# A change to a kernel

A Trainium2 kernel in Tile. Each change is traced through the code before it is run; then its result is given, and at the end why.

## The inputs

From the reference program:

~~~python
D_MODEL = 2048
BATCH = 1
SEQ = 256
DEPTH = 1
N_META = 16
EPS = 1e-6
M_HEADS = 4
M_WIDTH = D_MODEL // 2
M_HEAD_DIM = M_WIDTH // M_HEADS
M_GATES = 4 * M_HEADS
M_CHUNK = 64
M_CONV = 3
PAD_LOG_I = -30.0
D_HEADS = 8
D_V_DIM = (D_MODEL // 2) // D_HEADS
D_QK_DIM = D_V_DIM // 2
D_WIDTH = D_HEADS * D_V_DIM
D_QK_WIDTH = D_HEADS * 2 * D_QK_DIM
Q_BLOCK = 128
ROPE_THETA = 500000.0
ROPE_DIM = D_QK_DIM // 4
N_BRANCH = 2
IN_WIDTH = 4 * M_WIDTH + M_GATES + 2 * D_QK_WIDTH + D_WIDTH + N_BRANCH * D_MODEL
FFN_DIM = 11 * D_MODEL // 4
FFN_CONV = 3
kernel_name = "hybrid_mlstm_diffattn_gated_merge"
_first_inputs = setup_inputs
_narrow_inputs = setup_inputs
~~~

The reference program's inputs, by name, type and shape:

~~~text
x: float32 [1, 256, 2048]
meta_tokens: float32 [16, 2048]
norm1_g: float32 [1, 2048]
w_in: float32 [1, 2048, 11280]
mlstm_conv_w: float32 [1, 3, 2048]
mlstm_gate_bias: float32 [1, 16]
mlstm_norm_g: float32 [1, 1024]
lambda_q1: float32 [1, 64]
lambda_k1: float32 [1, 64]
lambda_q2: float32 [1, 64]
lambda_k2: float32 [1, 64]
diff_subln_g: float32 [1, 128]
w_branch_m: float32 [1, 1024, 2048]
w_branch_d: float32 [1, 1024, 2048]
w_out: float32 [1, 2048, 2048]
norm2_g: float32 [1, 2048]
w_up: float32 [1, 2048, 11264]
ffn_conv_w: float32 [1, 3, 11264]
w_down: float32 [1, 5632, 2048]
norm_f_g: float32 [2048]
~~~

## The kernel

This version passes the check below.

~~~python
from contextlib import ExitStack, contextmanager
from itertools import chain
import numpy as np
import concourse.bass as bass
import concourse.tile as tile
from concourse import mybir
from concourse._compat import with_exitstack
F32 = mybir.dt.float32
F32R = mybir.dt.float32r
AF = mybir.ActivationFunctionType
ALU = mybir.AluOpType
AX = mybir.AxisListType
PSUM = bass.MemoryType.PSUM
P = 128
D = 2048
SEQ = 256
NM = 16
L = SEQ + NM
EPS = 1e-6
LAM_INIT = 0.2
T0 = 14
NT = L - T0
FF = 5632
NEG = -1e30
ST = [(0, 16), (16, 128), (144, 128)]
C_ID, C_SEL, C_RC, C_RS, C_E = 0, 128, 640, 912, 1184
C_N = 1186
Q0, K0, V0, O0, G0 = 0, 1024, 2048, 3072, 4096
DQ0, DK0, DV0, GM0, GD0 = 4112, 5136, 6160, 7184, 9232
F0c, F1c, B2c, F2c, B0c, B1c, WN = 0, 260, 516, 774, 902, 904, 1034
def constants():
    c = np.zeros((P, C_N), np.float32)
    c[:, C_ID:C_ID + P] = np.eye(P)
    for i, first in enumerate((0, 8, 4, 12)):
        for h in range(4):
            c[[first + h, 16 + first + h], C_SEL + i * P + 32 * h] = 1.0
    inv = (500000.0 ** (-np.arange(0, 16, 2, dtype=np.float32) / np.float32(16))).astype(np.float32)
    ang = (np.arange(L, dtype=np.float32)[:, None] * inv[None, :]).astype(np.float32)
    cos, sin = np.cos(ang.astype(np.float64)).T, np.sin(ang.astype(np.float64)).T
    c[:, C_RC:C_RC + L] = 1.0
    for m in (0, 64):
        c[m:m + 8, C_RC:C_RC + L] = cos
        c[m + 8:m + 16, C_RC:C_RC + L] = cos
        c[m:m + 8, C_RS:C_RS + L] = -sin
        c[m + 8:m + 16, C_RS:C_RS + L] = sin
    c[0:16:2, C_E] = 1.0
    c[1:16:2, C_E + 1] = 1.0
    return c
@with_exitstack
def hybrid_layer(ctx, tc, x, meta, norm1_g, w_in, conv_w, gate_bias, mnorm_g, lq1, lk1, lq2, lk2,
                 subln_g, w_bm, w_bd, w_out, norm2_g, w_up, fconv_w, w_down, normf_g, cst, out):
    nc = tc.nc
    V, S, PE, G = nc.vector, nc.scalar, nc.tensor, nc.gpsimd
    x, w_in, conv_w, gate_bias, mnorm_g = x[0], w_in[0], conv_w[0], gate_bias[0], mnorm_g[0]
    norm1_g, norm2_g, subln_g = norm1_g[0], norm2_g[0], subln_g[0]
    w_bm, w_bd, w_out, w_up, fconv_w, w_down = w_bm[0], w_bd[0], w_out[0], w_up[0], fconv_w[0], w_down[0]
    out = out[0]
    const = ctx.enter_context(tc.tile_pool(name="const", bufs=1))
    units = ctx.enter_context(tc.tile_pool(name="units", bufs=48))
    wraw = ctx.enter_context(tc.tile_pool(name="wraw", bufs=6))
    wspl = ctx.enter_context(tc.tile_pool(name="wspl", bufs=4))
    vsm = ctx.enter_context(tc.tile_pool(name="vsm", bufs=2))
    tmp = ctx.enter_context(tc.tile_pool(name="tmp", bufs=8))
    tmp2 = ctx.enter_context(tc.tile_pool(name="tmp2", bufs=5))
    rbp = ctx.enter_context(tc.tile_pool(name="rbp", bufs=5))
    rbs = ctx.enter_context(tc.tile_pool(name="rbs", bufs=1))
    small = ctx.enter_context(tc.tile_pool(name="small", bufs=8))
    pacc = ctx.enter_context(tc.tile_pool(name="pacc", bufs=3, space=PSUM))
    pone = ctx.enter_context(tc.tile_pool(name="pone", bufs=1, space=PSUM))
    ptwo = ctx.enter_context(tc.tile_pool(name="ptwo", bufs=2, space=PSUM))
    def unit(shape, dtype=F32):
        return units.tile([P] + shape, dtype, tag="u", name="u")
    def pair(n):
        return unit([2, n], F32R), unit([2, n], F32R)
    def r1(n=NT, dtype=F32):
        return tmp.tile([P, n], dtype, tag="r1", name="r1")
    def t2(shape, dtype=F32):
        return tmp2.tile([P] + shape, dtype, tag="t2", name="t2")
    def sm(n):
        return small.tile([P, n], F32, tag=f"sm{n}", name=f"sm{n}")
    def acc():
        return pacc.tile([P, 512], F32, tag="acc", name="acc")
    def one():
        return pone.tile([P, 512], F32, tag="one", name="one")
    def two():
        return ptwo.tile([P, 2, 512], F32, tag="two", name="two")
    def low(out, src, hi):
        V.tensor_tensor(out=out, in0=src, in1=hi.bitcast(F32), op=ALU.subtract)
    @contextmanager
    def in_order():
        traced = nc.cur_bb.bb.instructions
        start, last = len(traced), {}
        yield
        for i in traced[start:]:
            if i.engine in last:
                behind(i, last[i.engine])
            last[i.engine] = i
    KIND = {AF.Exp: 0, AF.Ln: 0, AF.Silu: 1, AF.Sigmoid: 2}
    table, since = [None], []
    def behind(i, earlier):
        tc.add_manual_dep(i, earlier.name, mybir.DependencyInfo(
            mybir.DependencyClass.NoSync, mybir.DependencyReason.DATA), reason="in order")
    def activation(out, in_, func, **kw):
        k = KIND[func]
        if k != table[0]:
            before, since[:] = since[:], []
            table[0] = k
            if k == 0:
                first = S.preload_act_table_set("natural_log_exp_and_others").ins
                for i in before:
                    behind(first, i)
                before = [first]
                since.append(first)
            a = S.activation(out, in_, func, **kw)
            for j in before:
                behind(a.ins, j)
        else:
            a = S.activation(out, in_, func, **kw)
            behind(a.ins, since[0])
        since.append(a.ins)
        return a
    def split(hi, lo, src):
        S.copy(hi, src)
        low(lo, src, hi)
    def mul(o, a, b, eng=V):
        eng.tensor_tensor(out=o, in0=a, in1=b, op=ALU.mult)
    def add(o, a, b, eng=V):
        eng.tensor_tensor(out=o, in0=a, in1=b, op=ALU.add)
    def product(o, terms, first=True, last=True):
        ops = []
        for a, b in terms:
            ops += [(a[0], b[0])] + ([(a[0], b[1])] if len(b) > 1 else []) + ([(a[1], b[0])] if len(a) > 1 else [])
        for i, (p, q) in enumerate(ops):
            PE.matmul(o, p, q, start=first and i == 0, stop=last and i == len(ops) - 1)
    blocks = [(w_in, 16, Q0 + 256 * b, 256, 4) for b in range(1, 4)]
    blocks += [(w_in, 16, c0 + 256 * b, 256, 4) for c0 in (K0, V0, DQ0, DK0, DV0) for b in range(4)]
    blocks += [(w_in, 16, GM0 + 256 * b, 256, 4) for b in range(8)]
    blocks += [(w_in, 16, O0 + 256 * b, 256, 4) for b in range(4)]
    blocks += [(w_in, 16, GD0 + 256 * b, 256, 4) for b in range(8)]
    blocks += [(w, 8, 256 * b, 256, 4) for b in range(8) for w in (w_bm, w_bd)]
    blocks += [(w_out, 16, 256 * b, 256, 4) for b in range(8)]
    PARTS = [(0, 24, [(512 * n, 512) for n in range(4)]),
             (24, 20, [(512 * n, 512) for n in range(3)] + [(1536, 256), (1792, 256)])]
    for f0, nf, groups in PARTS:
        blocks += [(w_up, 16, c0 + P * f, 256, 4) for f in range(f0, f0 + nf, 2) for c0 in (0, FF)]
        blocks += [(w_down[P * f0:P * (f0 + nf)], nf, c0, n, 1024 // n) for c0, n in groups]
    QUERY0 = [(w_in, k, 4, Q0, 256) for k in range(0, 16, 4)]
    pieces = list(QUERY0)
    pieces += [(src, k, nk, c0, n) for src, kt, c0, n, nk in blocks for k in range(0, kt, nk)]
    KEEP = len(pieces) - 5
    raw, ready, used = [], [], [0]
    def load(upto):
        while len(raw) < min(upto, len(pieces)):
            src, k, nk, c0, n = pieces[len(raw)]
            r = wraw.tile([P, nk, n], F32, tag="raw", name="raw")
            nc.sync.dma_start(out=r, in_=src.rearrange("(k p) c -> p k c", p=P)[:, k:k + nk, c0:c0 + n])
            raw.append(r)
    def prepare(upto):
        while len(ready) < min(upto, len(pieces)):
            i = len(ready)
            load(i + 1)
            nk, n = pieces[i][2], pieces[i][4]
            if i < KEEP:
                hi = wspl.tile([P, nk, n], F32R, tag="hi", name="hi")
                lo = wspl.tile([P, nk, n], F32R, tag="lo", name="lo")
                split(hi, lo, raw[i])
                ready.append([(hi[:, k], lo[:, k]) for k in range(nk)])
            else:
                pairs = [pair(n) for _ in range(nk // 2)]
                for j, (hi, lo) in enumerate(pairs):
                    split(hi, lo, raw[i][:, 2 * j:2 * j + 2, :])
                ready.append([(hi[:, k], lo[:, k]) for hi, lo in pairs for k in range(2)])
            raw[i] = None
    def weights(ahead=3):
        i = used[0]
        used[0] += 1
        prepare(i + ahead)
        if ahead:
            load(i + 6)
        w, ready[i] = ready[i], None
        return w
    later = []
    def flush():
        todo, later[:] = later[:], []
        for f in todo:
            f()
    def gemm(src, kt, c0, ncols, xs, t0, nt, evac):
        nk = 1024 // ncols
        accs = [acc() for _ in range(ncols // P)]
        for k0 in range(0, kt, nk):
            assert pieces[used[0]] == (src, k0, nk, c0, ncols) or pieces[used[0]][1:] == (k0, nk, c0, ncols)
            w = weights()
            for ci, a in enumerate(accs):
                for k in range(k0, k0 + nk):
                    wk = [p[:, ci * P:(ci + 1) * P] for p in w[k - k0]]
                    xk = [p[:, k % 2, t0:t0 + nt] for p in xs[k // 2]]
                    product(a[:, :nt], [(wk, xk)], first=(k == 0), last=(k == kt - 1))
            flush()
            if k0 + nk == kt:
                for ci, a in enumerate(accs):
                    evac(ci, a[:, :nt])
            yield
    def run(g):
        for _ in g:
            pass
    def weave(front, back):
        for _ in front:
            next(back, None)
        run(back)
    table[0] = 0
    since.append(S.preload_act_table_set("natural_log_exp_and_others").ins)
    vec = lambda a: a.rearrange("(a b) -> a b", b=P)
    n1 = r1(P)
    nc.sync.dma_start(out=n1[0:16, :], in_=vec(norm1_g))
    xm = rbs.tile([P, D], F32, tag="w", name="xm")
    nc.sync.dma_start(out=xm[0:NM, :], in_=meta)
    graw = r1(256).rearrange("p (k c) -> p k c", k=16)
    nc.scalar.dma_start(out=graw, in_=w_in[:, G0:G0 + 16].rearrange("(k p) c -> p k c", p=P))
    xin = []
    for c in range(4):
        cols = slice(512 * c, 512 * (c + 1))
        xc = rbp.tile([P, 2, 512], F32, tag="rb", name="xc")
        nc.sync.dma_start(out=xc, in_=x.rearrange("(t p) c -> p t c", p=P)[:, :, cols])
        xin.append([xm[:, cols], xc[:, 0, :], xc[:, 1, :]])
        load(c + 1)
    ident = const.tile([P, P], F32, name="ident")
    G.memset(ident, 0.0)
    G.affine_select(out=ident, in_=ident, pattern=[[-1, P]], compare_op=ALU.not_equal, fill=1.0, base=0,
                    channel_multiplier=1)
    prm = r1(P)
    for k in range(3):
        nc.sync.dma_start(out=prm[16 * k:16 * k + 16, :], in_=vec(conv_w[k]))
    nc.sync.dma_start(out=prm[48:64, :], in_=vec(norm2_g))
    nc.sync.dma_start(out=prm[64:72, :], in_=vec(mnorm_g))
    nc.sync.dma_start(out=prm[72:73, :], in_=vec(subln_g))
    sel = t2([512])
    nc.sync.dma_start(out=sel[0:32], in_=cst[0:32, C_SEL:C_RC])
    rope = unit([2, L])
    nc.sync.dma_start(out=rope, in_=cst[:, C_RC:C_E].rearrange("p (a t) -> p a t", a=2))
    evod = const.tile([P, 2], F32, name="evod")
    nc.sync.dma_start(out=evod, in_=cst[:, C_E:C_N])
    gb = const.tile([P, 1], F32, name="gb")
    V.memset(gb, 0.0)
    nc.sync.dma_start(out=gb[0:16, :], in_=gate_bias.rearrange("(a b) -> a b", b=1))
    eps = const.tile([P, 1], F32, name="eps")
    V.memset(eps, EPS)
    onesr = const.tile([P, P], F32R, name="ones")
    V.memset(onesr.bitcast(F32), 1.0)
    ones = onesr.bitcast(F32)
    selr = const.tile([P, 224], F32R, name="selr")
    V.memset(selr.bitcast(F32), 0.0)
    V.memset(selr[:, 96:97].bitcast(F32), 1.0)
    def rsqrt(r, ss, n, work, bias=eps):
        a, t = work
        activation(r, ss, AF.Ln, bias=bias, scale=1.0 / n)
        activation(r, r, AF.Exp, scale=-0.5)
        V.tensor_scalar(out=a, in0=ss, scalar1=1.0 / n, scalar2=bias, op0=ALU.mult, op1=ALU.add)
        V.scalar_tensor_tensor(out=t, in0=r, scalar=-0.5, in1=r, op0=ALU.mult, op1=ALU.mult)
        mul(t, t, a)
        V.scalar_tensor_tensor(out=r, in0=t, scalar=1.5, in1=r, op0=ALU.add, op1=ALU.mult)
    n1gT = const.tile([P, 16], F32, name="n1gT")
    pt = one()
    PE.transpose(pt[:, 0:16], n1[0:16, :], ident[0:16, 0:16])
    V.tensor_copy(n1gT, pt[:, 0:16])
    us = [pair(L) for _ in range(8)]
    ssq = const.tile([P, 3, 4], F32, name="ssq")
    V.memset(ssq, 1.0)
    gq = [None, acc(), acc()]
    wg = unit([16, 32], F32R)
    rB = const.tile([P, L], F32, name="rB")
    def turn(f):
        pf = one() if f % 4 == 0 else acc() if f % 4 == 2 else two()[:, 0, :]
        for s, (t0, rows) in enumerate(ST):
            PE.transpose(pf[:, t0:t0 + rows], xin[f // 4][s][:rows, P * (f % 4):P * (f % 4 + 1)], ident[:rows, :rows])
        hi, lo = (u[:, f % 2, :] for u in us[f // 2])
        S.activation(hi, pf[:, 0:L], AF.Copy, scale=n1gT[:, f:f + 1])
        V.scalar_tensor_tensor(out=lo, in0=pf[:, 0:L], scalar=n1gT[:, f:f + 1], in1=hi.bitcast(F32),
                               op0=ALU.mult, op1=ALU.subtract)
    def square(eng, xt, so):
        sc = t2([512])[:xt.shape[0]]
        if eng is S:
            S.activation(sc, xt, AF.Square, accum_out=so)
        else:
            V.scalar_tensor_tensor(out=sc, in0=xt, scalar=1.0, in1=xt, op0=ALU.mult, op1=ALU.mult, accum_out=so)
    def squares(c):
        for s, eng in enumerate(SQ[c]):
            n = ST[s][1]
            square(eng, xin[c][s][:n, :], ssq[:n, s, c:c + 1])
    SQ = [(S, S, V), (V, S, V), (S, V, V), (V, S, V)]
    with in_order():
        turn(0)
        turn(1)
        prepare(1)
        turn(2)
        turn(3)
        for k in range(16):
            if k % 4 == 0:
                wq = weights(0)
            for ci in range(2):
                product(gq[1 + ci][:, :L], [([p[:, P * ci:P * (ci + 1)] for p in wq[k % 4]], [p[:, k % 2, :] for p in us[k // 2]])],
                        first=(k == 0), last=(k == 15))
            if k < 12:
                turn(k + 4)
            if k % 4 == 1:
                prepare(k // 4 + 2)
            if k in (2, 5, 8, 10):
                squares((2, 5, 8, 10).index(k))
            if k == 10:
                split(wg[:, :, 0:16], wg[:, :, 16:32], graw)
            if k == 11:
                st, ss = sm(3), sm(3)
                V.tensor_reduce(out=st, in_=ssq, axis=AX.X, op=ALU.add)
                rsqrt(ss, st, D, (sm(3), sm(3)))
                dg = [r1(P) for _ in range(3)]
                for s, (t0, rows) in enumerate(ST):
                    V.tensor_scalar(out=dg[s][:rows, :rows], in0=ident[:rows, :rows], scalar1=ss[:rows, s:s + 1],
                                    scalar2=None, op0=ALU.mult)
            if k in (12, 14):
                prepare(k // 2)
        gq[0] = two()[:, 0, :]
        product(gq[0][0:32, :L], [((wg[:, k],), [p[:, k % 2, :] for p in us[k // 2]]) for k in range(8)], last=False)
        pr = one()
        for s, (t0, rows) in enumerate(ST):
            PE.matmul(pr[:, t0:t0 + rows], ones[:rows, :], dg[s][:rows, :rows], start=True, stop=True)
        S.copy(rB, pr[:, 0:L])
        product(gq[0][0:32, :L], [((wg[:, k],), [p[:, k % 2, :] for p in us[k // 2]]) for k in range(8, 16)], first=False)
    prepare(8)
    rQ = rB[:, T0:L]
    pt = one()
    PE.transpose(pt[:, 0:73], prm[0:73, :], ident[0:73, 0:73])
    prmT = const.tile([P, 73], F32, name="prmT")
    V.tensor_copy(prmT, pt[:, 0:73])
    cw = lambda k, f: prmT[:, 16 * k + f:16 * k + f + 1]
    n2g, mng, slg = (lambda f: prmT[:, 48 + f:49 + f]), (lambda f: prmT[:, 64 + f:65 + f]), prmT[:, 72:73]
    slg8 = const.tile([P, 1], F32, name="slg8")
    V.tensor_scalar(out=slg8, in0=slg, scalar1=1.0 - LAM_INIT, scalar2=None, op0=ALU.mult)
    for i in range(2):
        mul(rope[:, i, :], rope[:, i, :], rB, G)
    qs, ks = [], []
    def conv_silu(dst, f, r, nt):
        hi, lo = pair(nt)
        dst.append((hi, lo))
        def evac(ci, a):
            j = f + ci
            u, c = r1(nt), r1(nt)
            mul(u, a, r)
            S.activation(c, u, AF.Copy, scale=cw(1, j))
            V.scalar_tensor_tensor(out=c[:, 1:nt], in0=u[:, 0:nt - 1], scalar=cw(0, j), in1=c[:, 1:nt],
                                   op0=ALU.mult, op1=ALU.add)
            V.scalar_tensor_tensor(out=c[:, 0:nt - 1], in0=u[:, 1:nt], scalar=cw(2, j), in1=c[:, 0:nt - 1],
                                   op0=ALU.mult, op1=ALU.add)
            activation(c, c, AF.Silu)
            split(hi[:, ci, :], lo[:, ci, :], c)
        return evac
    put = conv_silu(qs, 0, rQ, NT)
    for ci in range(2):
        put(ci, gq[1 + ci][:, T0:L])
    gsb = r1(L)
    mul(gsb[0:32], gq[0][0:32, 0:L], rB[0:32])
    S.activation(gsb[0:32], gsb[0:32], AF.Identity, bias=gb[0:32], scale=1.0)
    aT = const.tile([P, 2, 3, 4], F32, name="aT")
    m = unit([2, L])
    rows = rbp.tile([P, WN], F32, tag="rb", name="rows")
    def decay_terms():
        pli, plf = two(), two()
        for d in range(2):
            PE.matmul(pli[:, d, :L], sel[0:32, d * P:(d + 1) * P], gsb[0:32], start=True, stop=True)
            PE.matmul(plf[:, d, :L], sel[0:32, (2 + d) * P:(3 + d) * P], gsb[0:32], start=True, stop=True)
        li, lf, e, y, w = (unit([2, L]) for _ in range(5))
        S.copy(lf, plf[:, :, :L])
        S.copy(li, pli[:, :, :L])
        S.activation(e, lf, AF.Abs)
        activation(e, e, AF.Exp, scale=-1.0)
        yield
        V.tensor_scalar(out=y, in0=e, scalar1=1.0, scalar2=None, op0=ALU.add)
        V.tensor_scalar(out=w, in0=y, scalar1=1.0, scalar2=None, op0=ALU.subtract)
        V.tensor_tensor(out=e, in0=e, in1=w, op=ALU.subtract)
        activation(y, y, AF.Ln)
        activation(w, y, AF.Exp, scale=-1.0)
        yield
        mul(e, e, w)
        yield
        add(e, e, y)
        yield
        V.scalar_tensor_tensor(out=lf, in0=lf, scalar=0.0, in1=e, op0=ALU.min, op1=ALU.subtract)
        yield
        V.tensor_tensor_scan(out=m[:, 0, :], data0=lf[:, 0, :], data1=li[:, 0, :], initial=0.0, op0=ALU.add, op1=ALU.max)
        V.tensor_tensor_scan(out=m[:, 1, ::-1], data0=lf[:, 1, ::-1], data1=li[:, 1, ::-1], initial=0.0,
                             op0=ALU.add, op1=ALU.max)
        yield
        V.memset(rows[:, 258:260], 0.0)
        zero = unit([L])
        V.memset(zero, 0.0)
        acol = unit([2, L])
        for si, (s0, n) in enumerate(ST):
            cum = r1(L)
            V.tensor_tensor_scan(out=cum[:, s0:L], data0=lf[:, 0, s0:L], data1=zero[:, s0:L], initial=0.0,
                                 op0=ALU.add, op1=ALU.add)
            lo_t, at = max(s0, T0), (F0c, F1c, F2c)[si]
            V.tensor_tensor(out=rows[:, at:at + L - lo_t], in0=cum[:, lo_t:L], in1=m[:, 0, lo_t:L], op=ALU.subtract)
            V.tensor_tensor(out=acol[:, 0, s0:s0 + n], in0=li[:, 0, s0:s0 + n], in1=cum[:, s0:s0 + n], op=ALU.subtract)
            yield
            cum = r1(L)
            end, lo_c, at = s0 + n, min(s0, T0), (B0c, B1c, B2c)[si]
            rev = lambda a: a[:, lo_c:end][:, ::-1]
            V.tensor_tensor_scan(out=rev(cum), data0=rev(lf[:, 1, :]), data1=rev(zero), initial=0.0,
                                 op0=ALU.add, op1=ALU.add)
            V.tensor_tensor(out=rows[:, at:at + end - T0], in0=cum[:, T0:end], in1=m[:, 1, T0:end], op=ALU.subtract)
            V.tensor_tensor(out=acol[:, 1, s0:end], in0=li[:, 1, s0:end], in1=cum[:, s0:end], op=ALU.subtract)
            yield
        for d in range(2):
            pt = one()
            for si, (s0, n) in enumerate(ST):
                PE.transpose(pt[0:n, si * P:(si + 1) * P], acol[:, d, s0:s0 + n], ident)
            ptv = pt[:, 0:384].rearrange("p (s h q) -> p s h q", s=3, q=32)
            V.tensor_copy(aT[0:16, d, 0, :], ptv[0:16, 0, :, 0])
            V.tensor_copy(aT[:, d, 1:3, :], ptv[:, 1:3, :, 0])
            yield
    def keys():
        for b in range(4):
            yield from gemm(w_in, 16, K0 + 256 * b, 256, us, 0, L, conv_silu(ks, 8 + 2 * b, rB, L))
    def queries():
        for b in range(1, 4):
            yield from gemm(w_in, 16, Q0 + 256 * b, 256, us, T0, NT, conv_silu(qs, 2 * b, rQ, NT))
    weave(decay_terms(), chain(queries(), keys()))
    def values(c0, centred):
        v0 = [vsm.tile([P, 1024], F32R, tag="vsm", name="v0") for _ in range(2)]
        vs = []
        def put(b):
            v = pair(256)
            vs.append(([v0[0][0:16, 256 * b:256 * b + 256], v[0][:, 0, :], v[0][:, 1, :]],
                       [v0[1][0:16, 256 * b:256 * b + 256], v[1][:, 0, :], v[1][:, 1, :]]))
            vT = []
            def turn():
                pv = two()
                for ci in range(2):
                    for s in range(3):
                        s0 = ST[s][0]
                        PE.transpose(pv[:, ci, P * s:P * (s + 1)], vT[ci][:, s0:s0 + P], ident)
                pvs = pv[:, :, 0:384].rearrange("p c (s x) -> p s c x", s=3)
                if centred:
                    mu = sm(3)
                    V.tensor_reduce(out=mu, in_=pvs, axis=AX.XY, op=ALU.add)
                    V.tensor_scalar(out=mu, in0=mu, scalar1=-1.0 / 256, scalar2=None, op0=ALU.mult)
                for s in range(3):
                    n = ST[s][1]
                    ps = pvs[0:n, s]
                    hi, lo = (vs[b][i][s].rearrange("p (c x) -> p c x", c=2) for i in range(2))
                    if centred:
                        S.activation(hi, ps, AF.Identity, bias=mu[0:n, s:s + 1], scale=1.0)
                        V.scalar_tensor_tensor(out=lo, in0=ps, scalar=mu[0:n, s:s + 1], in1=hi.bitcast(F32),
                                               op0=ALU.add, op1=ALU.subtract)
                    else:
                        split(hi, lo, ps)
            def evac(ci, a):
                t = r1(L)
                vT.append(t)
                mul(t, a, rB)
                if ci == 1:
                    later.append(turn)
            return evac
        def all_():
            for b in range(4):
                yield from gemm(w_in, 16, c0 + 256 * b, 256, us, 0, L, put(b))
        return vs, all_()
    W, den = [], two()
    PARTS_W = [(F0c, 0, 0, 258), (F1c, 1, 2, 256), (F2c, 2, 130, 128)], [(B2c, 2, 0, 258), (B1c, 1, 0, 130), (B0c, 0, 0, 2)]
    def decays(h):
        FB = rbp.tile([P, WN], F32, tag="rb", name="FB")
        W.append(FB)
        G.partition_broadcast(FB, rows[32 * h:32 * h + 1, :])
        def mask(ap, n, base, cm):
            G.affine_select(out=ap, in_=ap, pattern=[[-cm, n]], compare_op=ALU.is_ge, fill=NEG, base=base,
                            channel_multiplier=cm)
        mask(FB[0:16, F0c:F0c + 2], 2, T0, -1)
        mask(FB[:, F1c:F1c + P], P, 0, -1)
        mask(FB[:, F2c:F2c + P], P, 0, -1)
        mask(FB[0:16, B0c:B0c + 2], 2, -T0, 1)
        mask(FB[:, B1c + 2:B1c + 130], P, 0, 1)
        mask(FB[:, B2c + 130:B2c + 258], P, 0, 1)
        for d, parts in enumerate(PARTS_W):
            for at, s, _, n in parts:
                ap = FB[0:ST[s][1], at:at + n]
                activation(ap, ap, AF.Exp, bias=aT[0:ST[s][1], d, s, h:h + 1], scale=1.0)
    def scores(h):
        FB = W[h]
        ps, p0 = two(), one()
        sc = [p0[:, 0:NT], ps[:, 0, 0:NT], ps[:, 1, 0:NT]]
        for s, (s0, n) in enumerate(ST):
            product(sc[s], [([t[:, c, s0:s0 + P] for t in ks[h]], [t[:, c, :] for t in qs[h]]) for c in range(2)])
        for parts in PARTS_W:
            for at, s, q, n in parts:
                r = ST[s][1]
                V.scalar_tensor_tensor(out=FB[0:r, at:at + n], in0=sc[s][0:r, q:q + n], scalar=1.0 / 16,
                                       in1=FB[0:r, at:at + n], op0=ALU.mult, op1=ALU.mult)
        hl = rbs.tile([P, 2, WN], F32R, tag="w", name="hl")
        hi, lo = hl[:, 0, :], hl[:, 1, :]
        split(hi, lo, FB)
        return hi, lo
    def sums(h, hl):
        for d, parts in enumerate(PARTS_W):
            for i, (at, s, q, n) in enumerate(parts):
                r = ST[s][1]
                product(den[:, d, q:q + n], [((selr[0:r, 96 - 32 * h:224 - 32 * h],), [t[0:r, at:at + n] for t in hl])],
                        first=(h == 0 and i == 0), last=(h == 3 and i == 2))
    en = unit([2, NT])
    def heads1():
        activation(en, m[:, :, T0:L], AF.Exp, scale=-1.0)
        decays(0)
        yield
        for h in range(4):
            if h < 3:
                decays(h + 1)
            hl = scores(h)
            yield
            yield
            yield
            sums(h, hl)
            yield
    vm, gen = values(V0, True)
    weave(heads1(), gen)
    hn = []
    def merged(h, rec):
        FB = W[h]
        rc = t2([2, NT])
        G.partition_broadcast(rc, rec[32 * h:32 * h + 1, :, :])
        for d, parts in enumerate(PARTS_W):
            for at, s, q, n in parts:
                r = ST[s][1]
                mul(FB[0:r, at:at + n], FB[0:r, at:at + n], rc[0:r, d, q:q + n], G)
        add(FB[0:16, F0c:F0c + 2], FB[0:16, F0c:F0c + 2], FB[0:16, B0c:B0c + 2])
        add(FB[:, F1c:F1c + P], FB[:, F1c:F1c + P], FB[:, B1c + 2:B1c + 130])
        V.tensor_copy(FB[:, F1c - 2:F1c], FB[:, B1c:B1c + 2])
        add(FB[:, B2c + 130:B2c + 258], FB[:, B2c + 130:B2c + 258], FB[:, F2c:F2c + P])
        hl = rbs.tile([P, 2, WN], F32R, tag="w", name="hl")
        hi, lo = hl[:, 0, :], hl[:, 1, :]
        split(hi[:, 0:774], lo[:, 0:774], FB[:, 0:774])
        return hi, lo
    def outputs(h, hl):
        num = two()
        for c in range(2):
            product(num[:, c, 0:NT], [([vm[h][i][s][:, P * c:P * (c + 1)] for i in range(2)],
                                       [t[0:ST[s][1], 258 * s:258 * s + 258] for t in hl]) for s in range(3)])
        sq, hi, lo = t2([2, NT]), t2([2, NT], F32R), t2([2, NT], F32R)
        S.activation(sq, num[:, :, 0:NT], AF.Square)
        S.copy(hi, sq)
        G.tensor_tensor(out=lo, in0=sq, in1=hi.bitcast(F32), op=ALU.subtract)
        return num, hi, lo
    def normed(h, num, hi, lo):
        var = one()[:, 0:NT]
        product(var, [((onesr,), (hi[:, c, :], lo[:, c, :])) for c in range(2)])
        r = r1()
        rsqrt(r, var, 256, (r1(), r1()))
        u = unit([2, NT])
        hn.append(u)
        for c in range(2):
            V.scalar_tensor_tensor(out=u[:, c, :], in0=num[:, c, 0:NT], scalar=mng(2 * h + c), in1=r,
                                   op0=ALU.mult, op1=ALU.mult)
    def heads2():
        rec = unit([2, NT])
        S.activation(rec, den[:, :, 0:NT], AF.Abs)
        V.tensor_tensor(out=rec, in0=rec, in1=en, op=ALU.max)
        V.reciprocal(rec, rec)
        hl = merged(0, rec)
        yield
        yield
        for h in range(4):
            o = outputs(h, hl)
            if h < 3:
                hl = merged(h + 1, rec)
            yield
            yield
            normed(h, *o)
            yield
            yield
    shuffle = [i + 8 if i < 8 else i - 8 if i < 16 else i for i in range(32)]
    dq, dk = [], []
    def roped(dst, c0, t0, nt):
        def put(b):
            u = unit([2, nt])
            hi, lo = pair(nt)
            dst.append((hi, lo))
            def evac(ci, a):
                S.copy(u[:, ci, :], a)
                if ci == 1:
                    table = lambda i: rope[:, i:i + 1, t0:t0 + nt].to_broadcast([P, 2, nt])
                    sw = unit([2, nt])
                    V.stream_shuffle(sw, u, shuffle)
                    mul(sw, sw, table(1), G)
                    mul(u, u, table(0))
                    add(u, u, sw)
                    split(hi, lo, u)
            return evac
        for b in range(4):
            yield from gemm(w_in, 16, c0 + 256 * b, 256, us, t0, nt, put(b))
    weave(heads2(), roped(dq, DQ0, T0, NT))
    run(roped(dk, DK0, 0, L))
    vd, gen = values(DV0, False)
    run(gen)
    lv = t2([4, 64])
    for i, v in enumerate((lq1, lq2, lk1, lk2)):
        nc.scalar.dma_start(out=lv[:, i, :], in_=v.to_broadcast([P, 64]))
    mul(lv[:, 0:2, :], lv[:, 0:2, :], lv[:, 2:4, :])
    le = sm(2)
    V.tensor_reduce(out=le, in_=lv[:, 0:2, :], axis=AX.X, op=ALU.add)
    activation(le, le, AF.Exp)
    lam = const.tile([P, 4], F32, name="lam")
    la, l_a, l_b, l_e = lam[:, 0:1], lam[:, 1:2], lam[:, 2:3], lam[:, 3:4]
    V.tensor_tensor(out=la, in0=le[:, 0:1], in1=le[:, 1:2], op=ALU.subtract)
    V.tensor_scalar(out=la, in0=la, scalar1=LAM_INIT, scalar2=None, op0=ALU.add)
    V.scalar_tensor_tensor(out=l_a, in0=la, scalar=-1.0, in1=la, op0=ALU.mult, op1=ALU.max)
    V.tensor_scalar(out=l_a, in0=l_a, scalar1=1.0, scalar2=None, op0=ALU.max)
    V.reciprocal(l_a, l_a)
    V.tensor_scalar(out=l_b, in0=la, scalar1=l_a, scalar2=-1.0, op0=ALU.mult, op1=ALU.mult)
    V.tensor_scalar(out=l_e, in0=l_a, scalar1=l_a, scalar2=EPS, op0=ALU.mult, op1=ALU.mult)
    def softmax(ps, nrow, nmap):
        p = t2([nmap, L])
        mx, su = sm(2), sm(2)
        V.tensor_reduce(out=mx[:nrow, :nmap], in_=ps, axis=AX.X, op=ALU.max)
        V.tensor_scalar(out=mx[:nrow, :nmap], in0=mx[:nrow, :nmap], scalar1=-0.125, scalar2=None, op0=ALU.mult)
        for i in range(nmap):
            activation(p[:nrow, i, :], ps[:, i, :], AF.Exp, bias=mx[:nrow, i:i + 1], scale=0.125,
                         accum_out=su[:nrow, i:i + 1])
        V.reciprocal(su[:nrow, :nmap], su[:nrow, :nmap])
        return p, su
    a15 = [const.tile([P, 3, 8, 2], F32R, name=f"a15{i}") for i in range(2)]
    def position15():
        qb = [r1(P, F32R) for _ in range(2)]
        for i in range(2):
            V.memset(qb[i].bitcast(F32), 0.0)
            for h in range(8):
                for m in range(2):
                    o, c = 64 * m, 16 * h + 2 * h + m
                    V.tensor_copy(qb[i][o:o + 64, c:c + 1], dq[h // 2][i][o:o + 64, h % 2, 1:2])
        ps = one()[0:16, 0:L]
        product(ps, [([t[:, 16 * h:16 * h + 16] for t in qb], [t[:, h % 2, :] for t in dk[h // 2]]) for h in range(8)])
        p, su = softmax(ps.unsqueeze(1), 16, 1)
        co = sm(1)
        V.tensor_scalar(out=co[:16], in0=evod[:16, 0:1], scalar1=l_a[:16], scalar2=None, op0=ALU.mult)
        V.scalar_tensor_tensor(out=co[:16], in0=evod[:16, 1:2], scalar=l_b[:16], in1=co[:16], op0=ALU.mult, op1=ALU.add)
        mul(co[:16], co[:16], su[:16, 0:1])
        V.tensor_scalar(out=p[:16, 0, :], in0=p[:16, 0, :], scalar1=co[:16], scalar2=None, op0=ALU.mult)
        yield
        pt = one()
        for s in range(3):
            PE.transpose(pt[:, 16 * s:16 * s + 16], p[0:16, 0, ST[s][0]:ST[s][0] + P], ident[0:16, 0:16])
        a = sm(24)
        av = a.rearrange("p (s h) -> p s h", s=3)
        V.tensor_reduce(out=av, in_=pt[:, 0:48].rearrange("p (s h m) -> p s h m", s=3, m=2), axis=AX.X, op=ALU.add)
        av = av.unsqueeze(3).to_broadcast([P, 3, 8, 2])
        split(a15[0], a15[1], av)
        yield
    bs = []
    def weigh(h, qt):
        ps = two()
        for p, q in ((0, 0), (0, 1), (1, 0)):
            for i in range(2):
                o = 64 * i
                PE.matmul(ps[:, i, 0:L], dq[h // 2][p][o:o + 64, h % 2, 2 + P * qt:2 + P * (qt + 1)],
                          dk[h // 2][q][o:o + 64, h % 2, :], start=(p, q) == (0, 0), stop=(p, q) == (1, 0))
        p, su = softmax(ps[:, :, 0:L], P, 2)
        mul(su, su, lam[:, 1:3])
        V.tensor_scalar(out=p[:, 1, :], in0=p[:, 1, :], scalar1=su[:, 1:2], scalar2=None, op0=ALU.mult)
        V.scalar_tensor_tensor(out=p[:, 0, :], in0=p[:, 0, :], scalar=su[:, 0:1], in1=p[:, 1, :],
                               op0=ALU.mult, op1=ALU.add)
        return p
    def turned(qt, p, pT):
        pt = one()
        for s in range(3):
            PE.transpose(pt[:, s * P:(s + 1) * P], p[:, 0, ST[s][0]:ST[s][0] + P], ident)
        at = 2 + P * qt
        split(pT[0][:, :, at:at + P], pT[1][:, :, at:at + P], pt[:, 0:384].rearrange("p (s c) -> p s c", s=3))
    def attended(h, pT):
        po = two()
        o = po[:, 0, 0:NT]
        c = slice(P * (h % 2), P * (h % 2 + 1))
        product(o, [([vd[h // 2][i][s][:, c] for i in range(2)], [t[0:ST[s][1], s, :] for t in pT]) for s in range(3)])
        sq, hi, lo = r1(), r1(NT, F32R), r1(NT, F32R)
        S.activation(sq, o, AF.Square)
        S.copy(hi, sq)
        G.tensor_tensor(out=lo, in0=sq, in1=hi.bitcast(F32), op=ALU.subtract)
        return po, hi, lo
    def subnormed(h, po, hi, lo):
        ms = po[:, 1, 0:NT]
        product(ms, [((onesr,), (hi, lo))])
        r, b = r1(), r1()
        rsqrt(r, ms, P, (r1(), r1()), l_e)
        V.scalar_tensor_tensor(out=b, in0=po[:, 0, 0:NT], scalar=slg8, in1=r, op0=ALU.mult, op1=ALU.mult)
        if h % 2 == 0:
            bs.append(pair(NT))
        split(*(t[:, h % 2, :] for t in bs[-1]), b)
    def heads3():
        yield from position15()
        p0 = weigh(0, 0)
        for h in range(8):
            p1 = weigh(h, 1)
            pT = [rbp.tile([P, 3, NT], F32R, tag="rb", name="pT") for _ in range(2)]
            for i in range(2):
                V.tensor_copy(pT[i][:, :, 0:2], a15[i][:, :, h, :])
            yield
            turned(0, p0, pT)
            yield
            turned(1, p1, pT)
            if h < 7:
                p0 = weigh(h + 1, 0)
            yield
            o = attended(h, pT)
            yield
            subnormed(h, *o)
    def gates(dst, c0):
        def put():
            g = unit([2, NT])
            dst.append(g)
            return lambda ci, a: mul(g[:, ci, :], a, rQ)
        for b in range(8):
            yield from gemm(w_in, 16, c0 + 256 * b, 256, us, T0, NT, put())
    gm, gd, as_ = [], [], []
    weave(heads3(), gates(gm, GM0))
    def out_gate(h):
        hi, lo = pair(NT)
        as_.append((hi, lo))
        def evac(ci, a):
            s = r1()
            mul(s, a, rQ)
            activation(s, s, AF.Sigmoid)
            mul(s, s, hn[h][:, ci, :])
            split(hi[:, ci, :], lo[:, ci, :], s)
        return evac
    for h in range(4):
        run(gemm(w_in, 16, O0 + 256 * h, 256, us, T0, NT, out_gate(h)))
    run(gates(gd, GD0))
    ms = []
    for b in range(8):
        parts = []
        for g in (gm[b], gd[b]):
            tc.keep_in_program_order(activation(g, g, AF.Sigmoid))
        hi, lo = pair(NT)
        ms.append((hi, lo))
        def one_(ci, a):
            t = r1()
            mul(t, a, gm[b][:, ci, :])
            parts.append(t)
        def both(ci, a):
            t = r1()
            mul(t, a, gd[b][:, ci, :])
            add(t, t, parts[ci])
            split(hi[:, ci, :], lo[:, ci, :], t)
        run(gemm(w_bm, 8, 256 * b, 256, as_, 0, NT, one_))
        run(gemm(w_bd, 8, 256 * b, 256, bs, 0, NT, both))
    hs = []
    hres = [[unit([512]) for _ in range(4)] for _ in range(2)]
    ssum = const.tile([P, NT], F32, name="ssum")
    for b in range(8):
        cols = slice(256 * b, 256 * (b + 1))
        xr = t2([2, 256])
        nc.scalar.dma_start(out=xr, in_=x.rearrange("(t p) c -> p t c", p=P)[:, :, cols])
        xm = r1(256)
        nc.scalar.dma_start(out=xm[0:2, :], in_=meta[T0:NM, cols])
        px = two()
        for ci in range(2):
            cc = slice(P * ci, P * (ci + 1))
            PE.transpose(px[:, ci, 0:2], xm[0:2, cc], ident[0:2, 0:2])
            for t in range(2):
                PE.transpose(px[:, ci, 2 + P * t:2 + P * (t + 1)], xr[:, t, cc], ident)
        xT = t2([2, NT])
        S.copy(xT, px[:, :, 0:NT])
        hi, lo = pair(NT)
        hs.append((hi, lo))
        hT = []
        def turn(b=b, hT=hT):
            ph = two()
            for ci in range(2):
                for t in range(2):
                    PE.transpose(ph[:, t, P * ci:P * (ci + 1)], hT[ci][:, 2 + P * t:2 + P * (t + 1)], ident)
            for t in range(2):
                S.copy(hres[t][b // 2][:, 256 * (b % 2):256 * (b % 2 + 1)], ph[:, t, 0:256])
        def evac(ci, a):
            j = 2 * b + ci
            h = r1()
            hT.append(h)
            add(h, a, xT[:, ci, :])
            S.activation(hi[:, ci, :], h, AF.Copy, scale=n2g(j))
            V.scalar_tensor_tensor(out=lo[:, ci, :], in0=h, scalar=n2g(j), in1=hi[:, ci, :].bitcast(F32),
                                   op0=ALU.mult, op1=ALU.subtract)
            if j == 0:
                S.activation(ssum, h, AF.Square)
            else:
                sq = r1()
                S.activation(sq, h, AF.Square)
                add(ssum, ssum, sq, G)
            if ci == 1:
                later.append(turn)
        run(gemm(w_out, 16, 256 * b, 256, ms, 0, NT, evac))
    r2 = const.tile([P, NT], F32, name="r2")
    def norm2():
        pr = one()[:, 0:NT]
        PE.matmul(pr, ones, ssum, start=True, stop=True)
        rsqrt(r2, pr, D, (r1(), r1()))
    later.append(norm2)
    fc = t2([3, P])
    nc.scalar.dma_start(out=fc[0:88], in_=fconv_w.rearrange("k (a b) -> a k b", b=P))
    fcT = const.tile([P, 3, 88], F32, name="fcT")
    pt = one()
    for k in range(3):
        PE.transpose(pt[:, 88 * k:88 * (k + 1)], fc[0:88, k, :], ident[0:88, 0:88])
    V.tensor_copy(fcT, pt[:, 0:264].rearrange("p (k f) -> p k f", k=3))
    gB = [rbp.tile([P, 1024], F32, tag="rb", name="gB") for _ in range(2)]
    for i in range(2):
        nc.scalar.dma_start(out=gB[i], in_=normf_g[1024 * i:1024 * (i + 1)].unsqueeze(0).to_broadcast([P, 1024]))
    def conv(a, f):
        u, z = r1(), r1(SEQ)
        mul(u, a, r2)
        S.activation(z, u[:, 2:NT], AF.Copy, scale=fcT[:, 1, f:f + 1])
        V.scalar_tensor_tensor(out=z, in0=u[:, 1:NT - 1], scalar=fcT[:, 0, f:f + 1], in1=z, op0=ALU.mult, op1=ALU.add)
        V.scalar_tensor_tensor(out=z[:, 0:SEQ - 1], in0=u[:, 3:NT], scalar=fcT[:, 2, f:f + 1], in1=z[:, 0:SEQ - 1],
                               op0=ALU.mult, op1=ALU.add)
        return z
    ssf = const.tile([P, 2, 5], F32, name="ssf")
    LATE = 256
    def finish(t):
        s, r = sm(1), sm(1)
        V.tensor_reduce(out=s, in_=ssf[:, t, :], axis=AX.X, op=ALU.add)
        rsqrt(r, s, D, (sm(1), sm(1)))
        for n in range(4):
            hv = hres[t][n]
            if n % 2:
                S.activation(hv[:, 0:512 - LATE * (n == 3)], hv[:, 0:512 - LATE * (n == 3)], AF.Copy, scale=r)
            else:
                V.tensor_scalar(out=hv, in0=hv, scalar1=r, scalar2=None, op0=ALU.mult)
            if n == 3:
                V.scalar_tensor_tensor(out=hv[:, 512 - LATE:512], in0=hv[:, 512 - LATE:512], scalar=r,
                                       in1=gB[1][:, 1024 - LATE:1024], op0=ALU.mult, op1=ALU.mult)
            nc.sync.dma_start(out=out[P * t:P * (t + 1), 512 * n:512 * (n + 1)], in_=hv)
    for f0, nf, groups in PARTS:
        final = f0 + nf == 44
        acts = []
        for f in range(f0, f0 + nf, 2):
            zs = []
            hi, lo = pair(SEQ)
            acts.append((hi, lo))
            def gate(ci, a):
                z = conv(a, f + ci)
                activation(z, z, AF.Silu)
                zs.append(z)
            def value(ci, a):
                z = conv(a, 44 + f + ci)
                mul(z, z, zs[ci])
                split(hi[:, ci, :], lo[:, ci, :], z)
            run(gemm(w_up, 16, P * f, 256, hs, 0, NT, gate))
            run(gemm(w_up, 16, FF + P * f, 256, hs, 0, NT, value))
        for g, (c0, n) in enumerate(groups):
            accs = [acc() for _ in range(2)]
            def down(t, j, w):
                product(accs[t][:, 0:n], [([p[:, j % 2, P * t:P * (t + 1)] for p in acts[j // 2]], w)],
                        first=(j == 0), last=(j == nf - 1))
            def evac(t):
                hv = hres[t][c0 // 512][:, c0 % 512:c0 % 512 + n]
                add(hv, accs[t][:, 0:n], hv)
                if final:
                    sq = t2([512])[:, 0:n]
                    S.activation(sq, hv, AF.Square, accum_out=ssf[:, t, g:g + 1])
                    if g < len(groups) - 1:
                        mul(hv, hv, gB[c0 // 1024][:, c0 % 1024:c0 % 1024 + n])
            if final and g == len(groups) - 1:
                kept = []
                for j in range(0, nf, 4):
                    kept += weights()
                    for i in range(j, j + 4):
                        down(0, i, kept[i])
                evac(0)
                finish(0)
                for j in range(nf):
                    down(1, j, kept[j])
                evac(1)
                finish(1)
            else:
                for j in range(0, nf, 1024 // n):
                    for i, w in enumerate(weights()):
                        for t in range(2):
                            down(t, j + i, w)
                for t in range(2):
                    evac(t)
_INS = ["x", "meta_tokens", "norm1_g", "w_in", "mlstm_conv_w", "mlstm_gate_bias", "mlstm_norm_g", "lambda_q1",
        "lambda_k1", "lambda_q2", "lambda_k2", "diff_subln_g", "w_branch_m", "w_branch_d", "w_out", "norm2_g",
        "w_up", "ffn_conv_w", "w_down", "norm_f_g"]
def kernel(**inputs):
    import concourse.bacc as _bacc
    import concourse.tile as _tile
    from concourse import mybir as _mybir
    from concourse.bass_utils import run_bass_kernel_spmd as _run
    nc = _bacc.Bacc("TRN2", target_bir_lowering=False, num_devices=1, dynamic_dma_scratch_size=1024)
    arrays, args = {}, []
    for name, a in [*((n, inputs[n]) for n in _INS), ("constants", constants())]:
        a = np.ascontiguousarray(a)
        arrays[f"in_{name}_dram"] = a
        args.append(nc.dram_tensor(f"in_{name}_dram", a.shape, _mybir.dt.from_np(a.dtype), kind="ExternalInput").ap())
    args.append(nc.dram_tensor("out_dram", (1, SEQ, D), F32, kind="ExternalOutput").ap())
    with _tile.TileContext(nc, schedule_with_timeline_sim=True) as tc:
        hybrid_layer(tc, *args)
    r = _run(nc, [arrays], core_ids=[0])
    return r.results[0]["out_dram"]
~~~

## The check

Each version is built for the chip and then run in the instruction-level simulator with its race detector on. The run must end, and the outputs must be finite and agree with the reference within bounds. A version can fail by a data race, a semaphore race, a deadlock, NaN or inf, wrong values, a read of memory that it has not written, or a refusal by the build. The simulator fills memory that was never written with NaN and refuses most reads of bytes that still belong to an earlier tile. Tile gives a tile its slot at its first write; tiles of one tag take their slots in the order in which the code first writes them, while other ready work may be reordered; a deadlock over slots is found when the kernel is built. The race detector takes semaphore waits and drains, with what follows from them, as order. Queue order serves between TensorE's matmuls and transposes, except in the row-tile case below; on another engine it does not order a compute instruction's write after an earlier compute instruction's read, whatever the distance. It also counts as data races, when nothing orders them, two engines on one PSUM bank and 32-partition quadrant, reads included; two matmuls from different row tiles of one tiling mode into one bank and quadrant; and two Pool instructions in which different Q7 cores both read or both write the same 16 partitions, the cores being counted from each operand's start partition. A wait on an engine's compute instruction covers its earlier compute instructions. Most reads of SBUF or PSUM bytes last written under another tensor's name are refused, padding included.

## Change 1, to the kernel above

~~~diff
--- before.py
+++ after.py
@@ -250,6 +250,10 @@
     selr = const.tile([P, 224], F32R, name="selr")
     V.memset(selr.bitcast(F32), 0.0)
     V.memset(selr[:, 96:97].bitcast(F32), 1.0)
+    rowr = const.tile([P, 4, P], F32R, name="rowr")
+    G.memset(rowr.bitcast(F32), 0.0)
+    for h in range(4):
+        G.memset(rowr[32 * h:32 * h + 1, h, :].bitcast(F32), 1.0)
     def rsqrt(r, ss, n, work, bias=eps):
         a, t = work
         activation(r, ss, AF.Ln, bias=bias, scale=1.0 / n)
@@ -520,14 +524,17 @@
     vm, gen = values(V0, True)
     weave(heads1(), gen)
     hn = []
-    def merged(h, rec):
+    def spread(h, rec):
+        rc = two()
+        for d in range(2):
+            product(rc[:, d, 0:NT], [((rowr[:, h, :],), [t[:, d, :] for t in rec])])
+        return rc
+    def merged(h, rc):
         FB = W[h]
-        rc = t2([2, NT])
-        G.partition_broadcast(rc, rec[32 * h:32 * h + 1, :, :])
-        for d, parts in enumerate(PARTS_W):
-            for at, s, q, n in parts:
-                r = ST[s][1]
-                mul(FB[0:r, at:at + n], FB[0:r, at:at + n], rc[0:r, d, q:q + n], G)
+        F01 = FB[:, F0c:F0c + 516].rearrange("p (s q) -> p s q", s=2)
+        mul(F01, F01, rc[:, 0:1, 0:NT].to_broadcast([P, 2, NT]))
+        for at, d, q, n in ((B1c, 1, 0, 130), (B0c, 1, 0, 2), (F2c, 0, 130, 128), (B2c, 1, 0, 258)):
+            mul(FB[:, at:at + n], FB[:, at:at + n], rc[:, d, q:q + n])
         add(FB[0:16, F0c:F0c + 2], FB[0:16, F0c:F0c + 2], FB[0:16, B0c:B0c + 2])
         add(FB[:, F1c:F1c + P], FB[:, F1c:F1c + P], FB[:, B1c + 2:B1c + 130])
         V.tensor_copy(FB[:, F1c - 2:F1c], FB[:, B1c:B1c + 2])
@@ -561,16 +568,21 @@
         S.activation(rec, den[:, :, 0:NT], AF.Abs)
         V.tensor_tensor(out=rec, in0=rec, in1=en, op=ALU.max)
         V.reciprocal(rec, rec)
-        hl = merged(0, rec)
+        rhl = pair(NT)
+        split(*rhl, rec)
+        yield
+        hl = merged(0, spread(0, rhl))
         yield
         yield
         for h in range(4):
+            if h < 3:
+                rc = spread(h + 1, rhl)
             o = outputs(h, hl)
+            yield
             if h < 3:
-                hl = merged(h + 1, rec)
-            yield
-            yield
+                hl = merged(h + 1, rc)
             normed(h, *o)
+            yield
             yield
             yield
     shuffle = [i + 8 if i < 8 else i - 8 if i < 16 else i for i in range(32)]
~~~

### Trace

1. The diff, hunk by hunk.
- Hunk 1: new `rowr`, `[P, 4, P]` F32R in pool `const` (SBUF, bufs=1), filled by one full `G.memset` and four one-partition `G.memset` calls at partitions 0, 32, 64, 96.
- Hunk 2: new `spread(h, rec)` takes a `two()` (PSUM, tag `two`, 2 slots of 2 banks) and runs matmuls with `rowr[:, h, :]`. `merged` now takes that PSUM tile and multiplies `FB` on VectorE; the `t2` tile, the `partition_broadcast` and the Pool multiplies are gone.
- Hunk 3: `heads2` adds `rhl = pair(NT)` (two slots of tag `u`), a split, moved `spread`/`merged` calls and changed yields.

2. Values of `spread`. `rowr[k, h, m]` is 1 only at k = 32h, so out[m, n] = sum over k of `rowr[k,h,m]*rec[k,d,n]` = rec[32h, d, n] on all 128 partitions. For h=0, 2 and 3 the source rows are 0, 64 and 96, as in the old `rec[32 * h:32 * h + 1]`. `product` with a one-element `a` and a two-element `b` gives (a0,b0) with start and (a0,b1) with stop, so hi + lo is summed. Each d has its own bank. Correct.

3. Could the other 124 rows of `rec` bring NaN through 0 * NaN? `den` rows outside 32h receive columns of `selr` that are zero, giving 0. `pli` and `plf` rows there are 0 since `sel` has ones only in columns 32h. Then lf = -ln 2, li = 0, m = max(m + lf, 0) = 0, `en` = 1 and rec = 1. Finite, so the suspicion closes.

4. Column arithmetic in `merged`. `F01` is columns 0..515 as 2 x 258. Segment 0 is F0 with q = 0..257. Segment 1 begins at 258 = F1c - 2, so column 260 meets q = 2, matching `(F1c, 1, 2, 256)`. Columns 258 and 259 hold the zeros of `V.memset(rows[:, 258:260], 0.0)` and are overwritten later by `V.tensor_copy(FB[:, F1c - 2:F1c], ...)`. The other four tuples match `PARTS_W`: B1c q 0 n 130, B0c q 0 n 2, F2c q 130 n 128, B2c q 0 n 258.
The rows beyond 16 of F0 and B0 are now multiplied too. They hold broadcast raw exponents, written and finite, and `outputs` reads only `t[0:ST[s][1], ...]`.

5. Operand legality. `mul` on V has one PSUM input and one SBUF input. The Trainium skill's PSUM page allows at most one PSUM tensor input for a VectorE instruction, so this holds. The output is fp32 in SBUF. GpSimd no longer touches `rc`, which it could not do in PSUM. `rowr` is written through `.bitcast(F32)` as `selr` is, and 1.0 and 0.0 are exact in any rounding.

6. Pool memsets. The full memset has core 2 on partitions 32..47. The memset of `rowr[32:33, 1, :]` starts at partition 32, so, counted from its start partition, core 0 writes there. The write-after-write overlap is inside one tile, and Tile records WAW through the tile's access history and owns all semaphores. Whether it gives this same-engine pair a wait is not printed. This remains a possible data race, not a certain one. The four small memsets touch disjoint partitions.

7. `two` slots. `den` is freed by `S.activation(rec, den..., AF.Abs)`. The pending `turn` of values block 3 is flushed at the first back step, after the new yield, and takes `pv`. Then come rc0, rc1, num0, rc2, num1. num0 waits for rc0, freed by the multiplies of `merged(0)`, which need no later `two`. rc2 waits for rc1, freed by `merged(1)`. num1 waits for num0, freed by `normed(0)`. Last: rc3 and num2 are live together, then num3. No cycle. Readers of `rc` and writers of the next tile differ in slot, and reuse waits for release.

8. `rbs` tag `w`, one slot: `merged(h+1)` writes `hl` after `outputs(h)` is traced, so the slot's last readers precede. `rbp` still holds the four FB. `u` slots at the peak of `heads2`: us 16, vm 8, rope 1, rec 1, rhl 2, hn 4, dq 8, and u and sw 2, making 42 of 48. `rhl` is freed before heads3. Closed.

9. SBUF space for `rowr`, 4*128*4 = 2048 bytes per partition. The pools all live to the end, so they add up (bytes per partition, each tile rounded to 32).
- units: 48 * 2176 = 104448.
- wraw: 6 * 4096 = 24576. wspl: tags `hi` and `lo`, 8 * 4096 = 32768.
- vsm: 2 * 4096 = 8192. tmp: 8 * 1088 = 8704. tmp2: 5 * 2176 = 10880, set by `t2([nmap, L])`, so losing the `[2, NT]` tile saves nothing.
- rbp: 5 * 4160 = 20800 (1034 * 4 = 4136). rbs: 8288 (2 * 1034 * 4 = 8272).
- small: tags sm1, sm2, sm3 at 256 each and sm24 at 768, making 1536.
- const before the change: ident 512, evod, gb and eps 96, ones 512, selr 896, n1gT 64, ssq 64, rB 1088, prmT 320, slg8 32, aT 96, lam 32, a15 384, ssum, r2 and fcT 3168, ssf 64, making 7328.
Sum without const: 104448 + 24576 + 32768 + 8192 + 8704 + 10880 + 20800 + 8288 + 1536 = 220192. With const: 227520.

10. The limit. The Trainium skill's SBUF page gives 224 KiB = 229376 bytes active per partition, less the descriptor scratch, which here is set by `dynamic_dma_scratch_size=1024`. That leaves 228352. The old total of 227520 fits with 832 to spare, consistent with the passing code. The new total is 227520 + 2048 = 229568, which is 1216 over, and 192 over even the full 229376.

11. Is the finding an artefact of rounding? Without any padding, const is 7088, rbp 20680, rbs 8272 and small 960, so the total drops by 240 + 120 + 16 + 576 = 952 to 228616. That still exceeds 228352 by 264. Only with both no padding and no scratch reserve would it fit, while the Tile pools are stated to pad.

12. Weighing. The dataflow, columns, PSUM slots and unit slots hold. The Pool memset pair is a possible race at run time. The allocation overflow comes first, at build, on every schedule. The forecast is a build refusal for lack of SBUF space.

Verdict before the run: the build refuses it (chance of passing: 10 in 100).

### Result

The version was refused by the build.

~~~text
ValueError: Not enough space for pool "small" with 1.5 kb per partition, max_allocated=0 in MemoryType.SB. There was 0.15625 kb per partition left
  Pool allocated at kernel.py:67
  line 911, in kernel: hybrid_layer(tc, *args)
~~~

## Trying a fix

Steps 9 to 11 found this: `rowr` adds 2048 bytes to `const`. The message puts it at pool `small`: 1.5 kb wanted, 0.15625 kb left, so 1376 bytes short. A repair can house the four selectors in existing slots; tag `u` has them. Step 6's Pool overlap goes too.

~~~diff
--- before.py
+++ after.py
@@ -251,8 +251,4 @@
     V.memset(selr.bitcast(F32), 0.0)
     V.memset(selr[:, 96:97].bitcast(F32), 1.0)
-    rowr = const.tile([P, 4, P], F32R, name="rowr")
-    G.memset(rowr.bitcast(F32), 0.0)
-    for h in range(4):
-        G.memset(rowr[32 * h:32 * h + 1, h, :].bitcast(F32), 1.0)
     def rsqrt(r, ss, n, work, bias=eps):
         a, t = work
@@ -525,4 +521,8 @@
     weave(heads1(), gen)
     hn = []
+    rowr = unit([4, P], F32R)
+    V.memset(rowr.bitcast(F32), 0.0)
+    for h in range(4):
+        V.memset(rowr[32 * h:32 * h + 1, h, :].bitcast(F32), 1.0)
     def spread(h, rec):
         rc = two()
~~~

Without `rowr` in `const` the padded total returns to 227520, leaving 672 bytes by the message's figures. Its 2048 bytes fit a 2176-byte `u` slot, raising the `heads2` peak from 42 to 43 of 48, freed after the last `spread`. VectorE memsets follow the pattern of `selr`. What remains is what the build refusal hid: an unforeseen slot cycle over `two`, or a race among the moved multiplies. Both look unlikely. Chance of passing: 84 in 100.

The patched version passed the check.

The run confirms that `rowr` fits a `u` slot and that the program passes in the simulator; it was not run on a chip. It does not measure the count of 43, which is only an upper bound: `rowr` and `rhl` are last read by `spread(3)`, before `normed(3)` can write the fourth tile of `hn`. The move out of `const` cures the shortage and keeps the change. The patch gives up the Pool fills, which now take VectorE instructions. The need of that swap is not proven. No other place needs mending.

## Why change 1 failed

All pools open together must fit in what the partition has left. The sum comes from the tile sizes and the bound from the build; the Trainium skill's SBUF page gives 224 KiB active per partition. Pool `const` has bufs=1 and stays open through `ctx`, so `rowr` was reserved for the whole kernel, although it is needed only in `heads2`. Before the change, `partition_broadcast` needed no selector, and a narrow margin protected the allocation.

On a chip. The build refuses this version, so no program exists and nothing reaches a chip.

The trace in hindsight. The trace's forecast was right, by the right cause; steps 9 and 10 decided it. The tile sizes in step 9 recount correctly. Step 10 is false in its limit: "That leaves 228352". The pools before `small` sum to 229568 - 1536 = 228032, and with the space that the message leaves, the limit is 228192. Hence "832 to spare" should be 672, and "1216 over" should be 1376. Step 11's "264" inherits that limit and becomes 424. No printed line explains the gap of 160 bytes. Step 8's 42 is an upper bound, not the peak: it counts `rec` and `rhl` together with all four tiles of `hn`, but `rec` is last read by `split(*rhl, rec)` and `rhl` by `spread(3)`, both before the fourth is written. Its conclusion that the slots suffice stands. Step 6's doubt stays open in the printed runs: the first build ended before any race check, and the patched version fills `rowr` on VectorE.

To carry over. When a change adds a tag, a larger tile or more bufs to a pool in a kernel whose SBUF is nearly full, add up in bytes every pool open at the same time, and see whether an existing rotating tag has a free slot large enough to hold it.
